# Two-pass MoBA scores from DMA-stacked hi/lo q and k tiles, with the q preparation for the MoBA pairs moved earlier in the head loop

A Trainium2 kernel in raw Bass, reviewed for correctness before it was run.

## The reference

~~~python
import jax, jax.numpy as jnp
from jax import lax
import numpy as np
D_MODEL = 1024
BATCH = 1
SEQ = 512
DEPTH = 1
MLA_HEADS = 8
MLA_NOPE_DIM = 64
MLA_ROPE_DIM = 32
MLA_V_DIM = 64
MLA_Q_RANK = 256
MLA_KV_RANK = 128
MOBA_HEADS = 8
MOBA_HEAD_DIM = 64
MOBA_BLOCK = 256
MOBA_TOPK = 3
MOBA_Q_CHUNK = 32
D_FF = 4 * D_MODEL
ROPE_THETA = 10000.0
NORM_EPS = 1e-6
Q_BLOCK = 128
NEG_INF = -1e30
MLA_WIDTH = MLA_HEADS * MLA_V_DIM
MOBA_WIDTH = MOBA_HEADS * MOBA_HEAD_DIM
MIX_WIDTH = MLA_WIDTH + MOBA_WIDTH
IN_COLS = MLA_Q_RANK + MLA_KV_RANK + MLA_ROPE_DIM + 3 * MOBA_WIDTH
kernel_name = 'hymba_mla_moba_sandwich_layer'
def rms_norm(x, g):
    xf = x.astype(jnp.float32)
    y = xf * lax.rsqrt(jnp.mean(xf * xf, axis=-1, keepdims=True) + NORM_EPS)
    return (y * g.astype(jnp.float32)).astype(x.dtype)
def rope(x, pos):
    half = x.shape[-1] // 2
    inv_freq = 1.0 / (ROPE_THETA ** (jnp.arange(half, dtype=jnp.float32) / half))
    ang = pos.astype(jnp.float32)[:, None] * inv_freq[None, :]
    cos = jnp.cos(ang).astype(x.dtype)
    sin = jnp.sin(ang).astype(x.dtype)
    x1 = x[..., :half]
    x2 = x[..., half:]
    return jnp.concatenate([x1 * cos - x2 * sin, x2 * cos + x1 * sin], axis=-1)
def causal_dense_attention(q, k, v, scale):
    B, H, S, Dq = q.shape
    Dv = v.shape[-1]
    nq = S // Q_BLOCK
    qb = q.reshape(B, H, nq, Q_BLOCK, Dq).transpose(2, 0, 1, 3, 4)
    k_pos = jnp.arange(S)
    def one(args):
        q_blk, start = args
        s = jnp.einsum('bhqd,bhkd->bhqk', q_blk, k).astype(jnp.float32) * scale
        q_pos = start + jnp.arange(Q_BLOCK)
        s = jnp.where(k_pos[None, :] <= q_pos[:, None], s, NEG_INF)
        p = jax.nn.softmax(s, axis=-1).astype(v.dtype)
        return jnp.einsum('bhqk,bhkd->bhqd', p, v)
    out = lax.map(one, (qb, jnp.arange(nq, dtype=jnp.int32) * Q_BLOCK))
    return out.transpose(1, 2, 0, 3, 4).reshape(B, H, S, Dv)
def mla_attention(c_q, c_kv, k_r, q_norm_g, w_q_up, kv_norm_g, w_kv_up, pos):
    B, S, _ = c_q.shape
    q = (rms_norm(c_q, q_norm_g) @ w_q_up).reshape(B, S, MLA_HEADS, MLA_NOPE_DIM + MLA_ROPE_DIM)
    q = q.transpose(0, 2, 1, 3)
    q_nope = q[..., :MLA_NOPE_DIM]
    q_rope = rope(q[..., MLA_NOPE_DIM:], pos)
    kv = (rms_norm(c_kv, kv_norm_g) @ w_kv_up).reshape(B, S, MLA_HEADS, MLA_NOPE_DIM + MLA_V_DIM)
    kv = kv.transpose(0, 2, 1, 3)
    k_nope = kv[..., :MLA_NOPE_DIM]
    v = kv[..., MLA_NOPE_DIM:]
    k_rope = rope(k_r[:, None, :, :], pos)
    k_rope = jnp.broadcast_to(k_rope, (B, MLA_HEADS, S, MLA_ROPE_DIM))
    q_full = jnp.concatenate([q_nope, q_rope], axis=-1)
    k_full = jnp.concatenate([k_nope, k_rope], axis=-1)
    scale = (MLA_NOPE_DIM + MLA_ROPE_DIM) ** -0.5
    return causal_dense_attention(q_full, k_full, v, scale)
def moba_attention(q, k, v):
    B, H, S, D = q.shape
    nb = -(-S // MOBA_BLOCK)
    s_pad = nb * MOBA_BLOCK
    pad = ((0, 0), (0, 0), (0, s_pad - S), (0, 0))
    k_p = jnp.pad(k, pad)
    v_p = jnp.pad(v, pad)
    k_blocks = k_p.reshape(B, H, nb, MOBA_BLOCK, D)
    v_blocks = v_p.reshape(B, H, nb, MOBA_BLOCK, D)
    k_mean = jnp.mean(k_blocks.astype(jnp.float32), axis=3)
    top = min(MOBA_TOPK, nb)
    n_chunks = S // MOBA_Q_CHUNK
    qc = q.reshape(B, H, n_chunks, MOBA_Q_CHUNK, D).transpose(2, 0, 1, 3, 4)
    b_idx = jnp.arange(B)[:, None, None, None]
    h_idx = jnp.arange(H)[None, :, None, None]
    blk_ids = jnp.arange(nb)
    offs = jnp.arange(MOBA_BLOCK)
    scale = D ** -0.5
    def one(args):
        q_blk, start = args
        cur = start // MOBA_BLOCK
        gate = jnp.einsum('bhqd,bhnd->bhqn', q_blk.astype(jnp.float32), k_mean)
        gate = jnp.where(blk_ids < cur, gate, NEG_INF)
        _, sel = lax.top_k(gate, top)
        sel_valid = sel < cur
        k_sel = k_blocks[b_idx, h_idx, sel]
        v_sel = v_blocks[b_idx, h_idx, sel]
        s_sel = jnp.einsum('bhqd,bhqnkd->bhqnk', q_blk, k_sel).astype(jnp.float32) * scale
        s_sel = jnp.where(sel_valid[..., None], s_sel, NEG_INF)
        s_sel = s_sel.reshape(B, H, MOBA_Q_CHUNK, top * MOBA_BLOCK)
        k_own = lax.dynamic_slice_in_dim(k_p, cur * MOBA_BLOCK, MOBA_BLOCK, axis=2)
        v_own = lax.dynamic_slice_in_dim(v_p, cur * MOBA_BLOCK, MOBA_BLOCK, axis=2)
        s_own = jnp.einsum('bhqd,bhkd->bhqk', q_blk, k_own).astype(jnp.float32) * scale
        q_pos = start + jnp.arange(MOBA_Q_CHUNK)
        k_pos = cur * MOBA_BLOCK + offs
        s_own = jnp.where(k_pos[None, :] <= q_pos[:, None], s_own, NEG_INF)
        p = jax.nn.softmax(jnp.concatenate([s_sel, s_own], axis=-1), axis=-1).astype(v.dtype)
        p_sel = p[..., :top * MOBA_BLOCK].reshape(B, H, MOBA_Q_CHUNK, top, MOBA_BLOCK)
        p_own = p[..., top * MOBA_BLOCK:]
        return (jnp.einsum('bhqnk,bhqnkd->bhqd', p_sel, v_sel)
                + jnp.einsum('bhqk,bhkd->bhqd', p_own, v_own))
    out = lax.map(one, (qc, jnp.arange(n_chunks, dtype=jnp.int32) * MOBA_Q_CHUNK))
    return out.transpose(1, 2, 0, 3, 4).reshape(B, H, S, D)
def setup_inputs(seed: int = 0) -> dict:
    key = jax.random.key(seed)
    ks = jax.random.split(key, 14)
    def nrm(k, shape, scale):
        return jax.random.normal(k, shape, jnp.float32) * scale
    def gain(k, n):
        return 1.0 + 0.05 * jax.random.normal(k, (DEPTH, n), jnp.float32)
    return {
        'x': nrm(ks[0], (BATCH, SEQ, D_MODEL), 1.0),
        'attn_pre_g': gain(ks[1], D_MODEL),
        'w_in': nrm(ks[2], (DEPTH, D_MODEL, IN_COLS), D_MODEL ** -0.5),
        'mla_q_norm_g': gain(ks[3], MLA_Q_RANK),
        'w_mla_q_up': nrm(ks[4], (DEPTH, MLA_Q_RANK, MLA_HEADS * (MLA_NOPE_DIM + MLA_ROPE_DIM)), MLA_Q_RANK ** -0.5),
        'mla_kv_norm_g': gain(ks[5], MLA_KV_RANK),
        'w_mla_kv_up': nrm(ks[6], (DEPTH, MLA_KV_RANK, MLA_HEADS * (MLA_NOPE_DIM + MLA_V_DIM)), MLA_KV_RANK ** -0.5),
        'w_out': nrm(ks[7], (DEPTH, MIX_WIDTH, D_MODEL), MIX_WIDTH ** -0.5),
        'attn_post_g': gain(ks[8], D_MODEL),
        'mlp_pre_g': gain(ks[9], D_MODEL),
        'w_up': nrm(ks[10], (DEPTH, D_MODEL, D_FF), D_MODEL ** -0.5),
        'w_down': nrm(ks[11], (DEPTH, D_FF, D_MODEL), D_FF ** -0.5),
        'mlp_post_g': gain(ks[12], D_MODEL),
    }
def reference(x, attn_pre_g, w_in, mla_q_norm_g, w_mla_q_up, mla_kv_norm_g, w_mla_kv_up,
              w_out, attn_post_g, mlp_pre_g, w_up, w_down, mlp_post_g):
    B, S, _ = x.shape
    pos = jnp.arange(S, dtype=jnp.int32)
    s1 = MLA_Q_RANK
    s2 = s1 + MLA_KV_RANK
    s3 = s2 + MLA_ROPE_DIM
    h = x
    for l in range(DEPTH):
        u = rms_norm(h, attn_pre_g[l])
        proj = u @ w_in[l]
        c_q = proj[..., :s1]
        c_kv = proj[..., s1:s2]
        k_r = proj[..., s2:s3]
        moba_qkv = proj[..., s3:].reshape(B, S, 3, MOBA_HEADS, MOBA_HEAD_DIM)
        moba_qkv = moba_qkv.transpose(2, 0, 3, 1, 4)
        mla_o = mla_attention(c_q, c_kv, k_r, mla_q_norm_g[l], w_mla_q_up[l],
                              mla_kv_norm_g[l], w_mla_kv_up[l], pos)
        moba_o = moba_attention(rope(moba_qkv[0], pos), rope(moba_qkv[1], pos), moba_qkv[2])
        mix = jnp.concatenate([
            mla_o.transpose(0, 2, 1, 3).reshape(B, S, MLA_WIDTH),
            moba_o.transpose(0, 2, 1, 3).reshape(B, S, MOBA_WIDTH)], axis=-1)
        h = h + rms_norm(mix @ w_out[l], attn_post_g[l])
        u = rms_norm(h, mlp_pre_g[l])
        a = jnp.square(jax.nn.relu(u @ w_up[l]))
        h = h + rms_norm(a @ w_down[l], mlp_post_g[l])
    return h
_drawn_inputs = setup_inputs
def setup_inputs(seed=0):
    import zlib
    import numpy as np
    out = dict(_drawn_inputs(seed))
    spreads = {}
    factors = {}
    for name, (base, spread) in spreads.items():
        noise = np.random.default_rng([zlib.crc32(name.encode()), seed]).standard_normal(out[name].shape)
        drawn = base * np.exp(spread * noise) if base else spread * noise
        out[name] = __import__('jax').numpy.asarray(drawn.astype(out[name].dtype))
    for name, factor in factors.items():
        out[name] = (out[name] * factor).astype(out[name].dtype)
    return out
~~~

## The kernel before

This version passed the check below.

Parts that the change does not touch are left out, as marked.

~~~python
from contextlib import ExitStack
import concourse.bass as bass
from concourse import mybir
F32 = mybir.dt.float32
F32R = mybir.dt.float32r
BF16 = mybir.dt.bfloat16
ALU = mybir.AluOpType
ACT = mybir.ActivationFunctionType
P = 128
EPS = 1e-6
NEG = -1e30
NOPE, ROPE, VD = 64, 32, 64
HEADS = 8
MOBA_D = 64
TOP = 512
def build(nc, x, attn_pre_g, w_in, mla_q_norm_g, w_mla_q_up, mla_kv_norm_g, w_mla_kv_up, w_out,
          attn_post_g, mlp_pre_g, w_up, w_down, mlp_post_g, rope_table, out):
    S, D = x.shape[1], x.shape[2]
    F = w_up.shape[2]
    QR, KVR = w_mla_q_up.shape[1], w_mla_kv_up.shape[1]
    NT = S // P
    ND = D // P
    NF = F // P
    CA = QR + KVR + ROPE
    HW = HEADS * MOBA_D
    QH = NOPE + ROPE
    CW = 2048
    NH = 2 * HEADS
    SCALE = [float(QH) ** -0.5] * HEADS + [float(MOBA_D) ** -0.5] * HEADS
# ... lines 30 to 38 left out
    sums = nc.dram_tensor("pair_sums", [NF // 2, P, CW], F32, kind="Internal").ap()
    IN_CH = [0, 1, 2, 3, 4, 5, 8, 9]
    Q_CH, KV_CH = 6, 7
    OUT_CH = [10, 11, 12, 13]
    UP_CH = 14
    DOWN_CH = UP_CH + NF // 2
    NO = len(OUT_CH)
    def w_slot(r):
        return 1 - r % 2 if r > KV_CH else r % 2
    GROUP_COLS = [(0, CA), (CA, HW), (CA + HW, HW), (CA + 2 * HW, HW)]
    TRI = NT * (NT + 1) // 2 * P
    with ExitStack() as ctx:
        def sb(name, shape, dt=F32, stack=ctx):
            return stack.enter_context(nc.sbuf_tensor(name, shape, dt))
        def sem(name):
            return ctx.enter_context(nc.semaphore(name))
# ... lines 55 to 71 left out
        s2 = sb("s2", [P, NF // 2, 2 * P])
        raw = [sb(f"w_raw{i}", [P, CW]) for i in range(2)]
        w_hi = [sb(f"w_hi{i}", [P, CW], F32R) for i in range(2)]
        w_lo = [sb(f"w_lo{i}", [P, CW], F32R) for i in range(2)]
        att = ExitStack()
        with ExitStack() as mla:
            cT_hi = sb("cT_hi", [P, 3, S], F32R, stack=mla)
            cT_lo = sb("cT_lo", [P, 3, S], F32R, stack=mla)
            wkv_hi = sb("wkv_hi", [P, HEADS * P], F32R, stack=mla)
            wkv_lo = sb("wkv_lo", [P, HEADS * P], F32R, stack=mla)
            q_nat = sb("q_nat", [P, NT, HEADS * QH], stack=mla)
        wo_hi = [sb(f"wo_hi{i}", [P, CW], F32R, stack=att) for i in range(2)]
        wo_lo = [sb(f"wo_lo{i}", [P, CW], F32R, stack=att) for i in range(2)]
        mq_nat = sb("mq_nat", [P, NT, HW], stack=att)
        mk_nat = sb("mk_nat", [P, NT, HW], stack=att)
        with ExitStack() as start:
            x_sb = sb("x_sb", [P, NT, D], stack=start)
            junk_pre = sb("junk_pre", [P, D], BF16, stack=start)
        v_sb = sb("v_sb", [P, 2, NT, HW], stack=att)
        qT_hi = [sb(f"qT_hi{i}", [P, S], F32R, stack=att) for i in range(2)]
        qT_lo = [sb(f"qT_lo{i}", [P, S], F32R, stack=att) for i in range(2)]
        kT_hi = [sb(f"kT_hi{i}", [P, S], F32R, stack=att) for i in range(2)]
        kT_lo = [sb(f"kT_lo{i}", [P, S], F32R, stack=att) for i in range(2)]
        with ExitStack() as pre:
            lat_g = sb("lat_g", [P, QR + KVR], stack=pre)
            rope_sb = sb("rope_sb", [P, NT, rope_table.shape[1]], stack=pre)
            cn = sb("cn", [P, NT, QR + KVR], stack=pre)
            kr = sb("kr", [P, NT, ROPE], stack=pre)
            krr = sb("krr", [P, NT, ROPE], stack=pre)
            rt1 = sb("rt1", [P, 2, HW], stack=pre)
            rt2 = sb("rt2", [P, 2, HW], stack=pre)
        probs = [sb(f"probs{i}", [P, TRI], stack=att) for i in range(2)]
        pT = [sb(f"pT{i}", [P, TRI], stack=att) for i in range(4)]
        att.close()
        act_sb = sb("act_sb", [P, NF, S])
        h_sb = sb("h_sb", [P, NT, D])
        relu = sb("relu", [P, 2, S])
        c11 = relu
        def u1(t):
            return u1_t[:, TOP * t:TOP * t + TOP]
        def u2(t):
            return s2[:, 2 * t:2 * t + 2, :].rearrange("p a n -> p (a n)")
        def u3(t):
            return s2[:, 2 * t + 4:2 * t + 6, :].rearrange("p a n -> p (a n)")
        a_hi = [sb(f"a_hi{i}", [P, 4, 2 * P], F32R) for i in range(3)]
        a_lo = [sb(f"a_lo{i}", [P, 4, 2 * P], F32R) for i in range(3)]
        post_g = sb("post_g", [P, D])
        with ExitStack() as norms:
            un = sb("un", [P, D], stack=norms)
            junk_post = sb("junk_post", [P, D], BF16, stack=norms)
        stage = [sb("stage0", [P, CW])]
        r_row = sb("r_row", [P, S])
        stage += [sb("stage1", [P, CW])]
        pair14 = sb("pair14", [P, CW])
        raw_more[0] = stage[0]
        ps = [ctx.enter_context(nc.psum_tensor(f"bank{b}", [P, TOP], F32)) for b in range(8)]
# ... lines 128 to 144 left out
        uT_full = sem("uT_full")
        uh = sem("uh")
        ul = sem("ul")
        proj = sem("proj")
        kr_c, krr_ready = sem("kr_c"), sem("krr_ready")
        cn_ready = sem("cn_ready")
        rope_m = sem("rope_m")
        roped = sem("roped")
        cT_full, krT_full = sem("cT_full"), sem("krT_full")
        ch, cl = sem("ch"), sem("cl")
        krh, krl = sem("krh"), sem("krl")
        qup, qup_c, q_roped = sem("qup"), sem("qup_c"), sem("q_roped")
        v_full, v_ready = sem("v_full"), sem("v_ready")
        qT_full, qh, ql = sem("qT_full"), sem("qh"), sem("ql")
        kT_full, kh, kl = sem("kT_full"), sem("kh"), sem("kl")
        s_full, s_nb, s_exp = sem("s_full"), sem("s_nb"), sem("s_exp")
        s_ri, s_norm = sem("s_ri"), sem("s_norm")
        pT_full, p3_ready, p4_ready = sem("pT_full"), sem("p3_ready"), sem("p4_ready")
        p5_ready = sem("p5_ready")
        o_full, oh, ol = sem("o_full"), sem("oh"), sem("ol")
        y_full = sem("y_full")
        y_s = sem("y_s")
        h_ready = sem("h_ready")
        up_full, relu_c, a_ready = sem("up_full"), sem("relu_c"), sem("a_ready")
        rT_full, row_ready = sem("rT_full"), sem("row_ready")
        ah, al = sem("ah"), sem("al")
        pair14_in, raw3_in = sem("pair14_in"), sem("raw3_in")
        stage_in, stage_out = [[sem(f"stage{j}_{d}") for j in range(2)] for d in ("in", "out")]
        stage_sums, last_sums = sem("stage_sums"), sem("last_sums")
        s3_ready, s2_ready, s1_ready, s4_ready = sem("s3_ready"), sem("s2_ready"), sem("s1_ready"), sem("s4_ready")
        dwh, dwl, d_used = sem("dwh"), sem("dwl"), sem("d_used")
# ... lines 176 to 180 left out
        PT_OFF = [0, TOP, 2 * TOP, 2 * TOP - P]
        def slot(i):
            return i % 2 if i < HEADS else (i // 2) % 2
        def before(i):
# ... lines 185 to 187 left out
        def by_kind(w):
            return w[:, :].rearrange("p (k h c) -> p h k c", h=HEADS, k=2)
        def prepared(i):
            return i < NH and (i < HEADS or i % 2 == 0)
        def preps(i):
            return i + 1 if i < HEADS else HEADS + (i - HEADS) // 2 + 1
        def q_bank(i):
# ... lines 195 to 199 left out
        S_AT = [(0, 0), (1, 0), (0, P), (2, 0)]
        S_ORDER = [3, 1, 0, 2]
        PT_AT = [(3, 0), (4, 0), (5, 0), (4, 3 * P)]
        PT_ORDER = [0, 1, 3, 2]
        PT_COPY = [(3, 0, TOP), (4, TOP, TOP), (5, 2 * TOP, 2 * P)]
        PIECE = 512
        OUT_PIECES = {i: [i - 6] for i in range(6, 14)}
# ... lines 207 to 213 left out
        NDOWN = N1 + N2 + N3
        LAST_ORDER = (2, 3, 0, 1)
# ... lines 216 to 227 left out
        KEPT = {N1 + N2 - 3: stage[1], N1 + N2 - 2: pair14}
# ... lines 229 to 238 left out
        def _(sp):
            def chunk(r, src, n):
                if r - 2 in OUT_CH:
                    sp.wait_ge(wo_ready, OUT_CH.index(r - 2) + 1)
                elif r >= 2:
                    sp.wait_ge(w_ready, r - 1)
                k = src.shape[1]
                dst = raw[r % 2][:, 0:n].rearrange("p (k n) -> p k n", k=k)
                sp.dma_start(dst, src).then_inc(raw_in[r % 2], 16)
            def in_chunk(i):
                g, part = i // 2, i % 2
                c0, n = GROUP_COLS[g]
                chunk(IN_CH[i], w_in_v[:, 4 * part:4 * part + 4, c0:c0 + n], 4 * n)
            def x_half(t, b):
                w = slice(TOP * b, TOP * b + TOP)
# ... lines 254 to 259 left out
                x_half(t, 0)
            x_half(0, 1)
            in_chunk(1)
            for t in range(1, NT):
                x_half(t, 1)
            sp.dma_start(rope_sb[:, :, :], rope_table.rearrange("(t p) c -> p t c", p=P)).then_inc(tab_in, 16)
            sp.dma_start(lat_g[:, 0:QR], mla_q_norm_g.to_broadcast([P, QR])).then_inc(lat_in, 16)
            sp.dma_start(lat_g[:, QR:], mla_kv_norm_g.to_broadcast([P, KVR])).then_inc(lat_in, 16)
            for i in range(2, 6):
                in_chunk(i)
            sp.dma_start(g_up[:, :], mlp_pre_g[0].rearrange("(k p) -> p k", p=P), allow_slow_non_contiguous=True).then_inc(g_up_in, 16)
            chunk(Q_CH, w_q_v, 2 * HEADS * QH)
            chunk(KV_CH, w_mla_kv_up.rearrange("o p n -> p o n"), HEADS * P)
            in_chunk(6)
            in_chunk(7)
            for i, r in enumerate(OUT_CH):
                chunk(r, w_out_v[:, 2 * i:2 * i + 2, :], CW)
            sp.wait_ge(o_full, NH // 2)
            for t in range(NT):
                sp.dma_start(h_sb[:, t, :], x_v[t]).then_inc(h_in[t], 16)
            sp.dma_start(post_g[:, :], attn_post_g.to_broadcast([P, D])).then_inc(g_post_in, 16)
            for j in range(2):
                chunk(UP_CH + j, w_up_v[:, :, 256 * j:256 * j + 256], CW)
            def load_pair(j, n):
                sp.dma_start(stage[j][:, :].rearrange("p (k n) -> p k n", k=2),
                             w_down_v[:, bass.ds(n * 2, 2), :]).then_inc(stage_in[j], 16)
            def store_sums(j, n):
                sp.dma_start(sums[bass.ds(n, 1)].rearrange("o p n -> p (o n)"), stage[j][:, :]).then_inc(stage_out[j], 16)
            def up_load(i, j):
                sp.wait_ge(w_ready, i * 2 + (UP_CH + j - 1 - NO))
                sp.dma_start(raw[j][:, :].rearrange("p (k n) -> p k n", k=ND),
                             w_up_v[:, :, bass.ds(i * 512 + j * 256, 256)]).then_inc(raw_in[j], 16)
# ... lines 292 to 296 left out
            def down_chunk(c):
                if c < 2:
                    sp.wait_ge(w_ready, DOWN_CH + c - 1 - NO)
                elif c == 3:
                    sp.wait_ge(up_full, NF)
                elif c > 3:
                    sp.wait_ge(dwl, c - 3)
                if c < N1:
                    src, n = w_down_v[:, 4 * c:4 * c + 4, 0:TOP], 4
                elif c < N1 + N2:
                    q = c - N1
                    src, n = (sums[q], 0) if q < N2 - 1 else (w_down_v[:, 2 * q:2 * q + 2, :], 2)
# ... lines 309 to 342 left out
        def _(pool):
# ... lines 344 to 354 left out
            def step(ins):
                own[0] += 1
                ins.then_inc(pool_step, 1)
                pool.wait_ge(pool_step, own[0])
            def rms(norm, t, n, n_sq, parts=1, by=None):
                s = stat[:, norm, t, :]
                add = EPS
# ... lines 362 to 414 left out
        def _(act):
            act.dma_start(g_in[:, :], attn_pre_g[0].rearrange("(k p) -> p k", p=P), allow_slow_non_contiguous=True).then_inc(g_in_in, 16)
            SLOT_LEFT = {2: (w_used, 1), 3: (proj, NT), 4: (w_used, 2), 5: (proj, 2 * NT), 6: (w_used, 3),
                         8: (proj, 3 * NT), 9: (qup, 2 * NT), 10: (w_used, 4), 11: (proj, 4 * NT),
# ... lines 419 to 485 left out
            for i in range(2):
                hi_part(kT_hi[i][NOPE:QH, :], ps[3][0:ROPE, :]).then_inc(krh, 1)
            in_hi(5)
            arrived(Q_CH)
            hi_part(w_hi[Q_CH % 2][:, 0:2 * HEADS * QH], raw[Q_CH % 2][:, 0:2 * HEADS * QH]).then_inc(wh_ready, 1)
            arrived(KV_CH)
            hi_part(by_kind(wkv_hi), by_head(raw[KV_CH % 2])).then_inc(wh_ready, 1)
            in_hi(6)
            for n in range(2 * NT):
                act.wait_ge(qup, n + 1)
                nc.scalar.copy(q_nat[:, n // 2, 4 * QH * (n % 2):4 * QH * (n % 2 + 1)],
                               ps[n][:, 0:4 * QH]).then_inc(qup_c, 1)
            for t in range(NT):
                act.wait_ge(v_full, t + 1)
                hi_part(v_sb[:, 0, t, :], ps[t][:, :]).then_inc(v_ready, 1)
            in_hi(7)
            def q_part(i):
                if prepared(i):
                    act.wait_ge(qT_full, preps(i))
                    if i >= 2:
                        act.wait_ge(s_full, 3 * (before(i) + 1))
                    rows = QH if i < HEADS else P
                    hi_part(qT_hi[slot(i)][0:rows, :], ps[q_bank(i)][0:rows, :]).then_inc(qh, 1)
            def k_part(i):
                if prepared(i):
                    act.wait_ge(kT_full, k_preps(i))
                    if i >= 2:
                        act.wait_ge(s_full, 3 * (before(i) + 1))
                    r0, rows = (NOPE * (i % 2), NOPE) if i < HEADS else (0, P)
                    hi_part(kT_hi[slot(i)][0:rows, :], ps[k_bank(i)][r0:r0 + rows, :]).then_inc(kh, 1)
            def exps(i, tiles):
                if i >= 2:
                    act.wait_ge(pT_full, 3 * (i - 1))
# ... lines 519 to 526 left out
            def p_part(i, n):
                if (n == 0 or i < HEADS) and 0 <= i < NH:
                    if n == 0 and i >= 4:
                        act.wait_ge(o_full, (i - 4) // 2 + 1)
                    b, to, w = PT_COPY[n]
                    act.wait_ge(pT_full, 3 * i + n + 1)
                    nc.scalar.copy(pT[i % 4][:, to:to + w], ps[b][:, 0:w]).then_inc((p3_ready, None, p5_ready)[n], 1)
            def o_part(m):
                act.wait_ge(o_full, m + 1)
                hi_part(uT_hi[:, m, :], ps[6][:, :]).then_inc(oh, 1)
            def out_piece(n):
                per = CW // PIECE
                c, w = n // per, slice(PIECE * (n % per), PIECE * (n % per) + PIECE)
                if n % per == 0:
                    arrived(OUT_CH[c])
                hi = w_hi[w_slot(OUT_CH[c])] if c < 2 else wo_hi[c - 2]
                hi_part(hi[:, w], raw[OUT_CH[c] % 2][:, w]).then_inc(wo_hi_ready, 1)
            for i in (0, 1):
                q_part(i)
                k_part(i)
            exps(0, S_ORDER)
            for t in range(NT):
                if t == 3:
                    q_part(2)
                    exps(1, S_ORDER[:1])
                    k_part(2)
                    exps(1, S_ORDER[1:])
                act.wait_ge(proj, 3 * NT + t + 1)
                hi_part(v_sb[:, 1, t, :], ps[4 + t][:, :], stat[:, 0, t, 3:4]).then_inc(v_ready, 1)
            p_part(0, 0)
            p_part(0, 2)
            for i in range(1, NH + 2):
                if i >= 2:
                    p_part(i - 1, 0)
                k_part(i + 2)
                if i >= 5 and i % 2:
                    o_part((i - 5) // 2)
                for n in OUT_PIECES.get(i, []):
                    out_piece(n)
                if i >= 2:
                    p_part(i - 1, 2)
                if i + 1 < NH:
                    exps(i + 1, S_ORDER[:1])
                q_part(i + 2)
                if i + 1 < NH:
                    exps(i + 1, S_ORDER[1:])
            o_part(NH // 2 - 1)
            for n in range(8, 16):
                out_piece(n)
            def mlp_hi(j, r):
                act.wait_ge(raw_in[j], (r - j) * 8 + 16)
                for k in range(ND):
                    w = slice(256 * k, 256 * k + 256)
                    last = hi_part(w_hi[1 - j][:, w], raw[j][:, w], g_up[:, k:k + 1])
                last.then_inc(wh_ready, 1)
            act.wait_ge(g_up_in, 16)
            for j in range(2):
                act.wait_ge(*SLOT_LEFT[UP_CH + j])
                mlp_hi(j, UP_CH + j)
            def y_squares(norm, n, t, scale=1.0):
                for b in range(2):
                    act.wait_ge(y_full, 2 * n + b + 1)
# ... lines 589 to 598 left out
            def down_w_hi(c):
# ... lines 600 to 602 left out
                if c == 1:
                    act.wait_ge(up_full, NF)
                elif c >= 2:
                    act.wait_ge(d_used, c - 1)
                for w in (slice(0, CW // 2), slice(CW // 2, CW)):
                    hi_part(w_hi[1 - c % 2][:, w], d_raw(c)[:, w]).then_inc(dwh, 1)
            def down_a_hi(c):
# ... lines 610 to 625 left out
                last.then_inc(ah, 1)
            def activation(i, tile):
                act.wait_ge(relu_c, i * 4 + (tile + 1))
                nc.scalar.activation(act_sb[:, bass.ds(i * 4 + tile, 1), :], relu[:, tile % 2:tile % 2 + 1, :],
                                     ACT.Square).then_inc(a_ready, 1)
            def up_step(i, first=False, last=False):
                for j in range(2):
                    if not (first and j == 0):
# ... lines 634 to 670 left out
        def _(dve):
# ... lines 672 to 756 left out
            for i in range(2):
                lo_part(kT_lo[i][NOPE:QH, :], ps[3][0:ROPE, :], kT_hi[i][NOPE:QH, :]).then_inc(krl, 1)
            in_lo(5)
            dve.wait_ge(wh_ready, Q_CH + 1)
# ... lines 761 to 781 left out
            in_lo(7)
            def maxes(i, tiles):
                for t in tiles:
                    n = S_ORDER.index(t)
                    b, c = S_AT[t]
                    dve.wait_ge(s_full, 3 * i + min(n + 1, 3))
                    if i >= 2:
                        dve.wait_ge(s_exp, NT * (i - 2) + n + 1)
# ... lines 790 to 793 left out
            def inverse_sums(i):
                for n, w in enumerate((slice(3, 4), slice(0, 3))):
# ... lines 796 to 798 left out
                    nc.vector.reciprocal(rs[:, i % 2, w], rs[:, i % 2, w]).then_inc(s_ri, 1)
            def q_part(i):
                if prepared(i):
                    dve.wait_ge(qh, preps(i))
                    rows = QH if i < HEADS else P
                    s = slot(i)
                    lo_part(qT_lo[s][0:rows, :], ps[q_bank(i)][0:rows, :], qT_hi[s][0:rows, :]).then_inc(ql, 1)
            def k_part(i):
                if prepared(i):
                    dve.wait_ge(kh, preps(i))
                    r0, rows = (NOPE * (i % 2), NOPE) if i < HEADS else (0, P)
                    s = slot(i)
                    lo_part(kT_lo[s][0:rows, :], ps[k_bank(i)][r0:r0 + rows, :], kT_hi[s][0:rows, :]).then_inc(kl, 1)
            def p_part(i, n):
                if (n == 1 or i >= HEADS) and 0 <= i < NH:
# ... lines 814 to 816 left out
                    dve.wait_ge(pT_full, 3 * i + n + 1)
                    nc.vector.tensor_copy(pT[i % 4][:, to:to + w], ps[b][:, 0:w]).then_inc((None, p4_ready, p5_ready)[n], 1)
            def o_part(m):
                dve.wait_ge(oh, m + 1)
                lo_part(uT_lo[:, m, :], ps[6][:, :], uT_hi[:, m, :]).then_inc(ol, 1)
            for i in (0, 1):
                q_part(i)
                k_part(i)
            maxes(0, S_ORDER)
            inverse_sums(0)
            for t in range(NT):
                if t == 3:
                    maxes(1, S_ORDER[:1])
                    q_part(2)
                    maxes(1, S_ORDER[1:])
                    k_part(2)
            inverse_sums(1)
            p_part(0, 1)
            def out_piece(n):
                per = CW // PIECE
                c, w = n // per, slice(PIECE * (n % per), PIECE * (n % per) + PIECE)
                dve.wait_ge(wo_hi_ready, n + 1)
                last = lo_part(wo_lo[c - 2][:, w], raw[c % 2][:, w], wo_hi[c - 2][:, w])
                if n % per == per - 1:
                    last.then_inc(wo_ready, 1)
            for i in range(1, NH + 2):
                if 2 <= i < NH:
                    inverse_sums(i)
                if i >= 2:
                    p_part(i - 1, 1)
                if i + 1 < NH:
                    maxes(i + 1, S_ORDER[:1])
                if i >= 2:
                    p_part(i - 1, 2)
                k_part(i + 2)
                if i >= 5 and i % 2:
                    o_part((i - 5) // 2)
                if i + 1 < NH:
                    maxes(i + 1, S_ORDER[1:])
                q_part(i + 2)
            o_part(NH // 2 - 1)
            for n in range(8, 16):
                out_piece(n)
            def mlp_lo(j, r):
                dve.wait_ge(wh_ready, r + (1 - NO))
                for k in range(ND):
                    w = slice(256 * k, 256 * k + 256)
                    last = lo_scaled(w_lo[1 - j][:, w], raw[j][:, w], g_up[:, k:k + 1], w_hi[1 - j][:, w])
                last.then_inc(w_ready, 1)
            for j in range(2):
                mlp_lo(j, UP_CH + j)
            halves = [0]
            def scaled(norm, t, y, n_sq, n_rstd, n_g):
                dve.wait_ge(g_post_in, n_g)
                for b in range(2):
                    w = slice(TOP * b, TOP * b + TOP)
                    if halves[0] >= 2:
                        dve.wait_ge(h_ready, halves[0] - 1)
                    halves[0] += 1
                    dve.wait_ge(sq, n_sq + b)
                    nc.vector.tensor_tensor(un[:, w], y(t, b), post_g[:, w], ALU.mult).then_inc(y_s, 1)
                dve.wait_ge(rstd, n_rstd)
                for b in range(2):
                    w = slice(TOP * b, TOP * b + TOP)
                    dve.wait_ge(y_s, halves[0] - 1 + b)
                    nc.vector.scalar_tensor_tensor(out=h_sb[:, t, w], in0=un[:, w], scalar=stat[:, norm, t, 3:4],
                                                   in1=h_sb[:, t, w], op0=ALU.mult, op1=ALU.add).then_inc(h_ready, 1)
# ... lines 884 to 894 left out
            def down_a_lo(c):
# ... lines 896 to 908 left out
                last.then_inc(al, 1)
            def up_step(i, first=False, last=False):
                for j in range(2):
                    if not (first and j == 0):
# ... lines 913 to 916 left out
                    for m in range(2):
# ... lines 918 to 920 left out
                        nc.vector.scalar_tensor_tensor(out=relu[:, m, :], in0=ps[2 * j + m][:, :], scalar=0.0,
                                                       in1=r_row[:, :], op0=ALU.max, op1=ALU.mult).then_inc(relu_c, 1)
                        if m == 0 and not (first and j == 0):
                            difference(i, j - 1)
                            block_sums(i, j - 1, last and j == 1)
            def difference(i, j):
                dve.wait_ge(a_ready, i * 4 + (2 * j + 1))
                a = act_sb[:, bass.ds(i * 4 + 2 * j, 1), :]
                nc.vector.tensor_tensor(a[:, :, 2 * P:], a[:, :, 0:2 * P], a[:, :, 2 * P:], ALU.subtract).then_inc(s3_ready, 1)
            def block_sums(i, j, kept=False):
                b11, b12, b21, b22 = ((pair14 if kept else stage[j % 2])[:, TOP * q:TOP * q + TOP] for q in range(4))
                if kept:
# ... lines 933 to 975 left out
            def scaled_y(t, n):
                for b in range(2):
# ... lines 978 to 981 left out
                    nc.vector.tensor_tensor(un[:, w], y_half(t, b), post_g[:, w], ALU.mult).then_inc(y_s, 1)
            def residual(t, n, halves, ready):
                dve.wait_ge(rstd, 5 * NT + n + 1)
                for b in range(2):
# ... lines 986 to 1040 left out
        def _(pe):
            def mm3(out, lh, ll, rh, rl, start, stop):
                nc.tensor.matmul(out, lh, rh, start=start, stop=False)
                nc.tensor.matmul(out, lh, rl, start=False, stop=False)
# ... lines 1045 to 1099 left out
            for t in range(NT):
                last = nc.tensor.transpose(ps[3][0:ROPE, P * t:P * t + P], krr[:, t, :], ident[:, :])
            last.then_inc(krT_full, 1)
            group(2, lambda part, t: part == 0 and pe.wait_ge(rope_m, t + 1))
# ... lines 1104 to 1106 left out
            for n in range(2 * NT):
# ... lines 1108 to 1110 left out
                for k in range(2):
                    w = slice(HEADS * QH * k + 4 * QH * hf, HEADS * QH * k + 4 * QH * (hf + 1))
                    last = mm3(ps[n][:, 0:4 * QH], cT_hi[:, k, P * t:P * t + P], cT_lo[:, k, P * t:P * t + P],
                               w_hi[Q_CH % 2][:, w], w_lo[Q_CH % 2][:, w], k == 0, k == 1)
                last.then_inc(qup, 1)
            pe.wait_ge(w_ready, KV_CH + 1)
            wv_hi, wv_lo = wkv_hi[:, HEADS * NOPE:], wkv_lo[:, HEADS * NOPE:]
            for t in range(NT):
                pe.wait_ge(qup_c, t + 1)
                last = mm3(ps[t][:, :], cT_hi[:, 2, P * t:P * t + P],
                           cT_lo[:, 2, P * t:P * t + P], wv_hi, wv_lo, True, True)
                last.then_inc(v_full, 1)
            def q_prep(i):
                if prepared(i):
                    if i == 0:
                        pe.wait_ge(v_ready, NT)
                        pe.wait_ge(q_roped, NT)
                    elif i >= 3:
                        pe.wait_ge(p5_ready, i - 2)
                    if i == HEADS:
                        pe.wait_ge(roped, 2 * NT)
                    b, rows = q_bank(i), QH if i < HEADS else P
                    src, c0 = (q_nat, QH * i) if i < HEADS else (mq_nat, MOBA_D * (i - HEADS))
                    for t in range(NT):
                        last = nc.tensor.transpose(ps[b][0:rows, P * t:P * t + P], src[:, t, c0:c0 + rows], ident[:, :])
                    last.then_inc(qT_full, 1)
            def k_prep(i):
                if i % 2 == 0 and i < NH:
                    b = k_bank(i)
                    if i in (2, 4):
                        pe.wait_ge(v_ready, NT + (3 if i == 2 else 4))
                    elif i > 4:
                        pe.wait_ge(kl, i if i <= HEADS else preps(i) - 1)
                    if i < HEADS:
                        w = slice(NOPE * i, NOPE * i + 2 * NOPE)
                        last = mm3(ps[b][:, :], wkv_hi[:, w], wkv_lo[:, w], cT_hi[:, 2, :], cT_lo[:, 2, :], True, True)
                    else:
                        c0 = MOBA_D * (i - HEADS)
                        for t in range(NT):
                            last = nc.tensor.transpose(ps[b][:, P * t:P * t + P], mk_nat[:, t, c0:c0 + P], ident[:, :])
                    last.then_inc(kT_full, 1)
            def scores(i, tiles=range(NT)):
                if 0 in tiles:
                    pe.wait_ge(kl, 2 if i == 0 else preps(i))
                    pe.wait_ge(ql, preps(i))
                s, r = slot(i), slice(0, QH)
                if i >= HEADS:
                    r = slice(MOBA_D * (i % 2), MOBA_D * (i % 2) + MOBA_D)
                for n in tiles:
                    t = S_ORDER[n]
                    b, c = S_AT[t]
                    if i >= 1:
                        pe.wait_ge(s_exp, NT * (i - 1) + (n + 1 if n < 2 else NT))
                    w, tok = P * (t + 1), slice(P * t, P * t + P)
                    last = mm3(ps[b][:, c:c + w], qT_hi[s][r, tok], qT_lo[s][r, tok], kT_hi[s][r, 0:w], kT_lo[s][r, 0:w],
                               True, True)
                    if n != 2:
                        last.then_inc(s_full, 1)
            def before_values(part, t):
                if part == 0:
                    pe.wait_ge(qup_c, NT + t + 1)
                elif t == 0:
                    for i in (0, 1):
                        q_prep(i)
                        k_prep(i)
                elif t == 2:
                    scores(0)
                elif t == 3:
                    q_prep(2)
                    scores(1)
                    k_prep(2)
            group(3, before_values)
            def probs_T(i, tiles):
                if tiles[0] == 0:
                    pe.wait_ge(s_norm, NT * (i + 1))
                for k in tiles:
                    b, c = PT_AT[k]
                    if i == 0 and k == 0:
                        pe.wait_ge(ql, 3)
                        pe.wait_ge(v_ready, NT + 2)
                    if i >= 1 and k < 3:
                        pe.wait_ge((p3_ready, p4_ready, p5_ready)[k], i)
                    if i >= 1 and k == 2:
                        pe.wait_ge(ql, preps(max(j for j in range(min(i + 3, NH)) if prepared(j))))
                    for t in range(k, NT):
                        last = nc.tensor.transpose(ps[b][:, c + P * (t - k):c + P * (t - k) + P],
                                                   probs[i % 2][:, p_off(t) + P * k:p_off(t) + P * k + P], ident[:, :])
                    if k != 1:
                        last.then_inc(pT_full, 1)
            def weighted(m, tiles):
                if 0 in tiles:
                    pe.wait_ge(p3_ready, 2 * m + 2)
                    if m >= 1:
                        pe.wait_ge(ol, m)
                if 1 in tiles:
                    pe.wait_ge(p4_ready, 2 * m + 2)
                    pe.wait_ge(p5_ready, 2 * m + 2)
                for k in tiles:
                    w = slice(PT_OFF[k], PT_OFF[k] + P * (NT - k))
                    for i in (2 * m, 2 * m + 1):
                        r0, vc = VD * (i % 2), slice(VD * (i % HEADS), VD * (i % HEADS) + VD)
                        last = nc.tensor.matmul(ps[6][r0:r0 + VD, P * k:TOP], v_sb[:, i // HEADS, k, vc], pT[i % 4][:, w],
                                                start=k == 0, stop=k == NT - 1)
                if tiles[-1] == NT - 1:
                    last.then_inc(o_full, 1)
            def out_rows(t, b, c, kk):
                tok, k = slice(P * t, P * t + P), 2 * c + kk
                s = w_slot(OUT_CH[c])
                hi, lo = (w_hi[s], w_lo[s]) if c < 2 else (wo_hi[c - 2], wo_lo[c - 2])
                w = slice(D * kk + TOP * b, D * kk + TOP * b + TOP)
                return mm3(ps[2 * t + b][:, :], uT_hi[:, k, tok], uT_lo[:, k, tok], hi[:, w], lo[:, w], k == 0, k == ND - 1)
            def out_tile(t, c):
                for kk in range(2):
                    for b in range(2):
                        last = out_rows(t, b, c, kk)
                return last
            def out_early(c):
                pe.wait_ge(wo_ready, c + 1)
                pe.wait_ge(s_exp, NT * NH)
                pe.wait_ge(ol, 2 * (c + 1))
                out_tile(0, c)
            probs_T(0, PT_ORDER)
            for i in range(1, NH + 2):
                if i == NH:
                    out_early(0)
                if 2 <= i <= NH:
                    probs_T(i - 1, PT_ORDER[:3])
                if i + 1 < NH:
                    scores(i + 1, (0,))
                if 2 <= i <= NH:
                    probs_T(i - 1, PT_ORDER[3:])
                if i + 1 < NH:
                    scores(i + 1, (1, 2, 3))
                q_prep(i + 2)
                if i == NH + 1:
                    out_early(1)
                if i >= 3 and i % 2:
                    weighted(i // 2 - 1, [0])
                if i >= 4 and i % 2 == 0:
                    weighted(i // 2 - 2, [1, 2, 3])
                k_prep(i + 3)
            weighted(NH // 2 - 1, [1, 2, 3])
            for c in range(2):
                for t in range(1, NT):
                    if c == 0 and t == NT - 1:
                        pe.wait_ge(ol, NH // 2)
                    last = out_tile(t, c)
                last.then_inc(w_used, 1)
            pe.wait_ge(wo_ready, NO)
            for t in range(NT):
# ... lines 1261 to 1265 left out
                if t >= 1:
                    pe.wait_ge(h_ready, 2 * t)
                    transposes(h_sb, t - 1)
            def up_block(bank, j, m, tok):
                for k in range(ND):
                    w = slice(256 * k + P * m, 256 * k + P * m + P)
                    last = mm3(ps[bank][:, tok], w_hi[1 - j][:, w], w_lo[1 - j][:, w], uT_hi[:, k, tok], uT_lo[:, k, tok],
                               k == 0, k == ND - 1)
                return last
            A, B = slice(0, 2 * P), slice(2 * P, 4 * P)
# ... lines 1276 to 1346 left out
NAMES = ["x", "attn_pre_g", "w_in", "mla_q_norm_g", "w_mla_q_up", "mla_kv_norm_g", "w_mla_kv_up", "w_out",
         "attn_post_g", "mlp_pre_g", "w_up", "w_down", "mlp_post_g"]
def kernel(**inputs):
# ... lines 1350 to 1355 left out
    args = [nc.dram_tensor(f"in_{name}", a.shape, mybir.dt.from_np(a.dtype), kind="ExternalInput").ap()
            for name, a in arrays.items()]
    out = nc.dram_tensor("out", arrays["x"].shape, F32, kind="ExternalOutput").ap()
# ... lines 1359 to 1362 left out
~~~

## The change

For the MoBA heads the contraction is only 64 rows deep, so the split-precision score product can place q_hi and q_lo on the two halves of the 128 partitions. It then needs two matmuls instead of three: the stacked q against k_hi repeated twice, and against k_lo repeated twice. SBUF-to-SBUF DMAs on the SP queue build the stacked tiles, double buffered by pair. The q transposes and splits of each MoBA pair are moved earlier in the loop so that the copies have time to land before the scores.

~~~diff
--- before.py
+++ after.py
@@ -101,8 +101,9 @@
             rt1 = sb("rt1", [P, 2, HW], stack=pre)
             rt2 = sb("rt2", [P, 2, HW], stack=pre)
         probs = [sb(f"probs{i}", [P, TRI], stack=att) for i in range(2)]
         pT = [sb(f"pT{i}", [P, TRI], stack=att) for i in range(4)]
+        q_stack, k_hi2, k_lo2 = [[sb(f"{n}{j}", [P, 2, S], F32R, stack=att) for j in range(2)] for n in ("q_stack", "k_hi_twice", "k_lo_twice")]
         att.close()
         act_sb = sb("act_sb", [P, NF, S])
         h_sb = sb("h_sb", [P, NT, D])
         relu = sb("relu", [P, 2, S])
@@ -156,8 +157,9 @@
         qup, qup_c, q_roped = sem("qup"), sem("qup_c"), sem("q_roped")
         v_full, v_ready = sem("v_full"), sem("v_ready")
         qT_full, qh, ql = sem("qT_full"), sem("qh"), sem("ql")
         kT_full, kh, kl = sem("kT_full"), sem("kh"), sem("kl")
+        stacked = sem("stacked")
         s_full, s_nb, s_exp = sem("s_full"), sem("s_nb"), sem("s_exp")
         s_ri, s_norm = sem("s_ri"), sem("s_norm")
         pT_full, p3_ready, p4_ready = sem("pT_full"), sem("p3_ready"), sem("p4_ready")
         p5_ready = sem("p5_ready")
@@ -271,10 +273,30 @@
             chunk(Q_CH, w_q_v, 2 * HEADS * QH)
             chunk(KV_CH, w_mla_kv_up.rearrange("o p n -> p o n"), HEADS * P)
             in_chunk(6)
             in_chunk(7)
-            for i, r in enumerate(OUT_CH):
-                chunk(r, w_out_v[:, 2 * i:2 * i + 2, :], CW)
+            def out_chunk(i):
+                chunk(OUT_CH[i], w_out_v[:, 2 * i:2 * i + 2, :], CW)
+            def stack(m):
+                s, d = slot(2 * m), m % 2
+                halves = (slice(0, MOBA_D), slice(MOBA_D, P))
+                def copies(tile, parts):
+                    for h in range(2):
+                        for n in range(2):
+                            sp.dma_start(tile[halves[n], h, :].bitcast(F32), parts[n][halves[h], :].bitcast(F32)).then_inc(stacked, 16)
+                if m >= HEADS // 2 + 2:
+                    sp.wait_ge(s_full, 3 * (2 * m - 2))
+                sp.wait_ge(ql, preps(2 * m))
+                copies(q_stack[d], (qT_hi[s], qT_lo[s]))
+                sp.wait_ge(kl, preps(2 * m))
+                copies(k_hi2[d], (kT_hi[s], kT_hi[s]))
+                copies(k_lo2[d], (kT_lo[s], kT_lo[s]))
+            out_chunk(0)
+            out_chunk(1)
+            for m in range(HEADS // 2, HEADS):
+                stack(m)
+                if m >= HEADS - 2:
+                    out_chunk(m - HEADS + 4)
             sp.wait_ge(o_full, NH // 2)
             for t in range(NT):
                 sp.dma_start(h_sb[:, t, :], x_v[t]).then_inc(h_in[t], 16)
             sp.dma_start(post_g[:, :], attn_post_g.to_broadcast([P, D])).then_inc(g_post_in, 16)
@@ -555,8 +577,10 @@
                 hi_part(v_sb[:, 1, t, :], ps[4 + t][:, :], stat[:, 0, t, 3:4]).then_inc(v_ready, 1)
             p_part(0, 0)
             p_part(0, 2)
             for i in range(1, NH + 2):
+                if i == HEADS - 2:
+                    q_part(HEADS)
                 if i >= 2:
                     p_part(i - 1, 0)
                 k_part(i + 2)
                 if i >= 5 and i % 2:
@@ -566,11 +590,14 @@
                 if i >= 2:
                     p_part(i - 1, 2)
                 if i + 1 < NH:
                     exps(i + 1, S_ORDER[:1])
-                q_part(i + 2)
+                if i + 2 < HEADS:
+                    q_part(i + 2)
                 if i + 1 < NH:
                     exps(i + 1, S_ORDER[1:])
+                if i + 3 > HEADS:
+                    q_part(i + 3)
             o_part(NH // 2 - 1)
             for n in range(8, 16):
                 out_piece(n)
             def mlp_hi(j, r):
@@ -843,8 +870,10 @@
                 if 2 <= i < NH:
                     inverse_sums(i)
                 if i >= 2:
                     p_part(i - 1, 1)
+                if i == HEADS - 2:
+                    q_part(HEADS)
                 if i + 1 < NH:
                     maxes(i + 1, S_ORDER[:1])
                 if i >= 2:
                     p_part(i - 1, 2)
@@ -852,9 +881,12 @@
                 if i >= 5 and i % 2:
                     o_part((i - 5) // 2)
                 if i + 1 < NH:
                     maxes(i + 1, S_ORDER[1:])
-                q_part(i + 2)
+                if i + 2 < HEADS:
+                    q_part(i + 2)
+                if i + 3 > HEADS:
+                    q_part(i + 3)
             o_part(NH // 2 - 1)
             for n in range(8, 16):
                 out_piece(n)
             def mlp_lo(j, r):
@@ -1125,9 +1157,9 @@
                     if i == 0:
                         pe.wait_ge(v_ready, NT)
                         pe.wait_ge(q_roped, NT)
                     elif i >= 3:
-                        pe.wait_ge(p5_ready, i - 2)
+                        pe.wait_ge(p5_ready, i - 2 if i < HEADS else i - 3)
                     if i == HEADS:
                         pe.wait_ge(roped, 2 * NT)
                     b, rows = q_bank(i), QH if i < HEADS else P
                     src, c0 = (q_nat, QH * i) if i < HEADS else (mq_nat, MOBA_D * (i - HEADS))
@@ -1149,22 +1181,28 @@
                         for t in range(NT):
                             last = nc.tensor.transpose(ps[b][:, P * t:P * t + P], mk_nat[:, t, c0:c0 + P], ident[:, :])
                     last.then_inc(kT_full, 1)
             def scores(i, tiles=range(NT)):
-                if 0 in tiles:
+                s, r = slot(i), slice(0, QH)
+                if 0 in tiles and i < HEADS:
                     pe.wait_ge(kl, 2 if i == 0 else preps(i))
                     pe.wait_ge(ql, preps(i))
-                s, r = slot(i), slice(0, QH)
-                if i >= HEADS:
-                    r = slice(MOBA_D * (i % 2), MOBA_D * (i % 2) + MOBA_D)
+                elif 0 in tiles:
+                    pe.wait_ge(stacked, 16 * 12 * (i // 2 - HEADS // 2 + 1))
                 for n in tiles:
                     t = S_ORDER[n]
                     b, c = S_AT[t]
                     if i >= 1:
                         pe.wait_ge(s_exp, NT * (i - 1) + (n + 1 if n < 2 else NT))
                     w, tok = P * (t + 1), slice(P * t, P * t + P)
-                    last = mm3(ps[b][:, c:c + w], qT_hi[s][r, tok], qT_lo[s][r, tok], kT_hi[s][r, 0:w], kT_lo[s][r, 0:w],
-                               True, True)
+                    if i < HEADS:
+                        last = mm3(ps[b][:, c:c + w], qT_hi[s][r, tok], qT_lo[s][r, tok], kT_hi[s][r, 0:w], kT_lo[s][r, 0:w],
+                                   True, True)
+                    else:
+                        d, h = i // 2 % 2, i % 2
+                        nc.tensor.matmul(ps[b][:, c:c + w], q_stack[d][:, h, tok], k_hi2[d][:, h, 0:w], start=True, stop=False)
+                        last = nc.tensor.matmul(ps[b][:, c:c + w], q_stack[d][:, h, tok], k_lo2[d][:, h, 0:w],
+                                                start=False, stop=True)
                     if n != 2:
                         last.then_inc(s_full, 1)
             def before_values(part, t):
                 if part == 0:
@@ -1190,9 +1228,9 @@
                         pe.wait_ge(v_ready, NT + 2)
                     if i >= 1 and k < 3:
                         pe.wait_ge((p3_ready, p4_ready, p5_ready)[k], i)
                     if i >= 1 and k == 2:
-                        pe.wait_ge(ql, preps(max(j for j in range(min(i + 3, NH)) if prepared(j))))
+                        pe.wait_ge(ql, preps(i + 2 if i < HEADS - 3 else HEADS if i < HEADS - 1 else min((i - 1) // 2 * 2 + 4, NH - 2)))
                     for t in range(k, NT):
                         last = nc.tensor.transpose(ps[b][:, c + P * (t - k):c + P * (t - k) + P],
                                                    probs[i % 2][:, p_off(t) + P * k:p_off(t) + P * k + P], ident[:, :])
                     if k != 1:
@@ -1232,17 +1270,22 @@
             probs_T(0, PT_ORDER)
             for i in range(1, NH + 2):
                 if i == NH:
                     out_early(0)
+                if i == HEADS - 2:
+                    q_prep(HEADS)
                 if 2 <= i <= NH:
                     probs_T(i - 1, PT_ORDER[:3])
                 if i + 1 < NH:
                     scores(i + 1, (0,))
                 if 2 <= i <= NH:
                     probs_T(i - 1, PT_ORDER[3:])
                 if i + 1 < NH:
                     scores(i + 1, (1, 2, 3))
-                q_prep(i + 2)
+                if i + 2 < HEADS:
+                    q_prep(i + 2)
+                elif i + 3 > HEADS:
+                    q_prep(i + 3)
                 if i == NH + 1:
                     out_early(1)
                 if i >= 3 and i % 2:
                     weighted(i // 2 - 1, [0])
~~~

## The check

The check is the build for the chip, then a run in the instruction-level simulator with its race detector on. The run must end, and the outputs must be finite and agree with the reference within bounds. The ways it can end:

A. it passes
B. a data race: two accesses to the same memory (SBUF, PSUM or DRAM) that nothing orders, a PSUM bank conflict among them
C. a semaphore race: a wait that different increments can meet, or an increment or clear that is not ordered with a wait and can change what the wait sees
D. deadlock or hang: instructions wait on each other for ever, whether the build finds the cycle, the simulator stops, or the run times out
E. NaN or inf turns up in an output or on the way
F. wrong values: finite, but they differ from the reference by more than the check allows
G. a read of memory that was never written or still holds another tile's data, or an access out of bounds
H. the build refuses the kernel: no space, an operand or instruction that the hardware rules do not allow, or a check of the builder such as low-precision accumulation
I. the chip stops the program with an error

## The review, before the run

**SBUF space.** The six new tiles take 4 KiB per partition each, 24 KiB in all. By the visible shapes the `att` region grows from about 110 to 134 KiB. The later region (`act_sb` to `pair14`) takes about 138 KiB, so the peak does not rise. The new tiles lie under `post_g`, `un`, `junk_post`, `stage`, `r_row` and `pair14`. SP loads there only after `sp.wait_ge(o_full, NH // 2)`, and the `un`, `junk_post` and `r_row` writes follow the out-projection, so all scores are done. Safe.

**`stacked` counts.** Each `stack(m)` issues 3 × 4 DMAs, adding 192. `scores(8)` waits for 192, `scores(10)` for 384, and so on. Increments of the next pair cannot meet an earlier wait. `stack(5)` needs `ql` at 10, hence `q_prep(10)`, which PE issues at the end of trip 7, after the `scores(8)` wait. Pairs 6 and 7 behave alike. Safe.

**Stack tile reuse.** `stack(6)` waits `s_full` ≥ 30, so heads 8 and 9 have finished reading buffer 0. `stack(7)` waits for 36. The source slots `qT_*`/`kT_*` are rewritten only after `s_full` passes the previous pair, whose scores followed the copies. Safe if the hidden `before` gives 9 for 12 and 11 for 14.

**Layout and numerics.** `q_stack[d][:, h]` holds hi in rows 0–63 and lo in rows 64–127 of head h, and both k tiles repeat the same rows. The two matmuls give all four partial products, one more than before. The DMA bitcasts both sides to F32, so there is no cast on the hardware queue. A builder rule about f32r producers is a small risk.

**SP order.** `out_chunk(2)` after `stack(6)` waits `wo_ready` ≥ 1, which follows ACT piece 3 in trip 9. `stack(7)` is needed only in trip 13. No cycle found.

**Bank 5.** The body of `q_bank` is hidden. From i = 3 on, q must use bank 5. `q_prep` waits on `p5_ready`, `probs_T` with k == 2 waits on `ql`, and the other banks belong to scores (0–2), probability transposes (3, 4), output (6) and k (7). A q transpose fills all 512 columns.

The new `probs_T` expression checks out: j = 4 → q 6, j = 5 and 6 → q 8, j = 7 and 8 → q 10, j = 9 → q 12. This protects q data from the next probability transpose.

It does not protect one q preparation from the next. In the old order, `probs_T(5, [2])` and `scores(7, (0,))` stood between `q_prep(7)` and `q_prep(8)`, and both waited `ql` ≥ 8. Now `q_prep(7)` ends the score work of trip 5, and `if i == HEADS - 2: q_prep(HEADS)` opens trip 6.

The PE waits between the two are:
- `weighted(1, [0])`: `p3_ready` ≥ 4 and `ol` ≥ 1.
- `k_prep(8)`: `kl` ≥ 8.
- `q_prep(8)`: `p5_ready` ≥ 8 − 3 = 5 and `roped` ≥ 8.

None covers the reads of q 7:
- In trip 5 ACT runs `k_part(7)`, `p_part(4, 2)` (the fifth `p5_ready`), `exps(6, S_ORDER[:1])`, then `q_part(7)`.
- DVE runs `k_part(7)` (the eighth `kl`), `o_part(0)`, three `maxes`, then `q_part(7)`.

Every semaphore PE waits on is raised before `q_part(7)` on either engine. PE may therefore write q 8 into `ps[5]` while ACT's `hi_part` and DVE's `lo_part` for head 7 have still to read it. By the order of work this is also likely in time, since PE has only the two matmuls of `weighted(1, [0])` and four k transposes to run after `ol` reaches 1. The Trainium skill's "PSUM — Partial Sum Buffer" page says different engines must be kept apart per bank and quadrant.

A wait for `ql` ≥ preps(7) = 8 before `q_prep(HEADS)` would close it. Later preparations (10, 12, 14) each follow a `probs_T` k == 2 wait on the preceding q, so they are ordered.

Least trusted place: `q_prep(HEADS)` at the top of trip 6 against `q_part(7)` on bank 5. If no race were reported, head 7 would get wrong q values.

Chances: A 8%, B 78%, C 2%, D 3%, E 1%, F 3%, G 1%, H 3%, I 1%.

Forecast: B

## The result

The version failed with a data race.

~~~text
PsumBankConflict: PSUM bank conflict (core 0): PE WRITE(bank5) and the earlier Activation READ(bank5) both use PSUM bank 5, partitions 0-31, and nothing orders them: the earlier instruction is Activation instruction #132 and engine PE is only synchronized with Activation instructions through #130. Two engines may not access one 2048-byte PSUM bank within the same 32-partition quadrant at the same time, reads included and whether or not their bytes overlap (here partitions 0-95 on Activation and 0-127 on PE): the bank is one single-ported RAM per partition and the hardware does not arbitrate. On trn2 the NEFF runs to completion and NRT reports TRAINIUM_NC_ERROR_TYPE_PSUM_COLLISION (NRT_EXEC_COMPLETED_WITH_ERR, code 1004), a colliding read can return corrupted data and a colliding Activation or DVE write is mostly dropped; measured for every pairing of a PE write, an Activation read or write and a DVE read or write in one block, clean across quadrants and across banks. Order the two with a semaphore wait, or put them on different banks. (neuron-cc's scheduler fences such pairs, in a pass concourse does not run; Tile serializes the accesses to each PSUM bank.)
Prior Instruction I-910 : ACT Activation wait:S[s_full]>=18 out=[dt.float32r@qT_hi1_set:[[512, 96], [1, 512]]] in=[dt.float32@bank5_set:[[512, 96], [1, 512]], 0, 1, 0] func=ActivationFunctionType.Copy  update:S[qh]++1
Current Instruction I-3607 :  PE Matmult wait:S[roped]>=8 out=[dt.float32@bank5_set:[[512, 128], [1, 128]]] in=[dt.float32@ident_set:[[128, 128], [1, 128]], dt.float32@mq_nat_set:[[2048, 128], [1, 128]]] start_tensor_calc=True stop_tensor_calc=True is_transpose=True tile_size=(128, 128) tile_position=(0, 0) 
~~~

## The repair

A later version passed the same check. Against the failing version:

~~~diff
--- before.py
+++ after.py
@@ -572,22 +572,22 @@
                     q_part(2)
                     exps(1, S_ORDER[:1])
                     k_part(2)
                     exps(1, S_ORDER[1:])
                 act.wait_ge(proj, 3 * NT + t + 1)
                 hi_part(v_sb[:, 1, t, :], ps[4 + t][:, :], stat[:, 0, t, 3:4]).then_inc(v_ready, 1)
             p_part(0, 0)
             p_part(0, 2)
             for i in range(1, NH + 2):
+                if i >= 2:
+                    p_part(i - 1, 0)
                 if i == HEADS - 2:
                     q_part(HEADS)
-                if i >= 2:
-                    p_part(i - 1, 0)
                 k_part(i + 2)
                 if i >= 5 and i % 2:
                     o_part((i - 5) // 2)
                 for n in OUT_PIECES.get(i, []):
                     out_piece(n)
                 if i >= 2:
                     p_part(i - 1, 2)
                 if i + 1 < NH:
                     exps(i + 1, S_ORDER[:1])
@@ -1151,18 +1151,21 @@
                 pe.wait_ge(qup_c, t + 1)
                 last = mm3(ps[t][:, :], cT_hi[:, 2, P * t:P * t + P],
                            cT_lo[:, 2, P * t:P * t + P], wv_hi, wv_lo, True, True)
                 last.then_inc(v_full, 1)
             def q_prep(i):
                 if prepared(i):
                     if i == 0:
                         pe.wait_ge(v_ready, NT)
                         pe.wait_ge(q_roped, NT)
+                    elif i == HEADS:
+                        pe.wait_ge(p5_ready, HEADS - 3)
+                        pe.wait_ge(ql, preps(HEADS - 1))
                     elif i >= 3:
                         pe.wait_ge(p5_ready, i - 2 if i < HEADS else i - 3)
                     if i == HEADS:
                         pe.wait_ge(roped, 2 * NT)
                     b, rows = q_bank(i), QH if i < HEADS else P
                     src, c0 = (q_nat, QH * i) if i < HEADS else (mq_nat, MOBA_D * (i - HEADS))
                     for t in range(NT):
                         last = nc.tensor.transpose(ps[b][0:rows, P * t:P * t + P], src[:, t, c0:c0 + rows], ident[:, :])
                     last.then_inc(qT_full, 1)
@@ -1265,28 +1268,30 @@
             def out_early(c):
                 pe.wait_ge(wo_ready, c + 1)
                 pe.wait_ge(s_exp, NT * NH)
                 pe.wait_ge(ol, 2 * (c + 1))
                 out_tile(0, c)
             probs_T(0, PT_ORDER)
             for i in range(1, NH + 2):
                 if i == NH:
                     out_early(0)
-                if i == HEADS - 2:
-                    q_prep(HEADS)
                 if 2 <= i <= NH:
                     probs_T(i - 1, PT_ORDER[:3])
                 if i + 1 < NH:
                     scores(i + 1, (0,))
-                if 2 <= i <= NH:
+                if i == HEADS - 2:
+                    q_prep(HEADS)
+                elif 2 <= i <= NH:
                     probs_T(i - 1, PT_ORDER[3:])
                 if i + 1 < NH:
                     scores(i + 1, (1, 2, 3))
+                if i == HEADS - 2:
+                    probs_T(i - 1, PT_ORDER[3:])
                 if i + 2 < HEADS:
                     q_prep(i + 2)
                 elif i + 3 > HEADS:
                     q_prep(i + 3)
                 if i == NH + 1:
                     out_early(1)
                 if i >= 3 and i % 2:
                     weighted(i // 2 - 1, [0])
                 if i >= 4 and i % 2 == 0:
~~~

## Which parts matter

Each of these was run through the same check:

- only the part of the repair at lines 581 to 584 (from `if i == HEADS - 2:`) of the failing version: failed with a data race, as before
- only the part of the repair at lines 1160 to 1160 (from `elif i >= 3:`) of the failing version: passed the check
- only the part of the repair at lines 1274 to 1275 (from `if i == HEADS - 2:`) of the failing version: deadlocked ("DeadlockException: Deadlock detected! / simulate(): machine quiescent with 40 timeline(s) still parked — deadlock: /   core 0 I-1880: parked on SemWait { wait: SyncWait { sync_type: semaphore, id: 154, ant_name: Some("qh"), wait_mode: sem_ge_imm, wait_value: Some(9), wait_reg: None }, receive_overhead_ns: 7 }")
- only the part of the repair at lines 1280 to 1280 (from `if 2 <= i <= NH:`) of the failing version: failed with a data race, as before
- only the part of the repair at lines 1284 to 1284 (from `if i + 2 < HEADS:`) of the failing version: failed with a data race, as before

## Why

**The cause.** Bank 5 holds the q transposes of head 7 and then those of head 8, and nothing orders the second write after the reads of the first. The change opens PE's trip 6 with

`if i == HEADS - 2:` / `q_prep(HEADS)`

and relaxes the wait inside `q_prep` to `pe.wait_ge(p5_ready, i - 2 if i < HEADS else i - 3)`, which is 5 for head 8.

**The two instructions in the message.** The earlier one is an ACT copy from `bank5_set` into `qT_hi1_set`, 96 rows, with `wait:S[s_full]>=18` and an update of `qh`. That fits `hi_part` in ACT's `q_part(7)`: slot 1, `QH` = 96 rows, and 18 = 3 × 6. The later one is a PE transpose of `mq_nat` into bank 5 with `wait:S[roped]>=8`, which is `q_prep(8)`.

**Order of events.** PE issues `q_prep(7)` in trip 5, followed by `weighted(1, [0])` and `k_prep(8)`, and then `q_prep(8)` at the top of trip 6. Its waits in between are `p3_ready` ≥ 4, `ol` ≥ 1, `kl` ≥ 8, `p5_ready` ≥ 5 and `roped` ≥ 8.

In trip 5 ACT runs `p_part(4, 2)`, `exps(6, S_ORDER[:1])` and `q_part(7)`, in that order. The fifth `p5_ready` comes from `p_part(4, 2)`, before the read of q 7. The message's #130 against #132 fits this, with one exp between. DVE's `q_part(7)` likewise follows its eighth `kl`.

**Why the old order was safe.** `q_prep(8)` stood after the scores of trip 6. The `probs_T(5, ...)` wait and the `scores(7, (0,))` wait came before it, and both required `ql` ≥ 8. The old `p5_ready` ≥ 6 also came after ACT's `q_part(7)`, because `p_part(5, 2)` runs in trip 6. The move stepped over the first two, and the `- 3` dropped the third. Keeping 6 at the new place would block PE, because the sixth `p5_ready` needs `probs_T(5, ...)`, which now comes later (not run).

**What removes it.** The part at line 1160 passed alone. It adds, for `i == HEADS`,

`pe.wait_ge(ql, preps(HEADS - 1))`

which is `ql` ≥ 8. The eighth `ql` is raised by DVE's `lo_part` for head 7, and DVE reached it only after `dve.wait_ge(qh, preps(i))` ≥ 8, which ACT's copy raised. One wait therefore covers both readers. It is a real ordering and a cure. In the same branch, `p5_ready` stays at `HEADS - 3` = 5, as it was.

**What does not remove it.**
- The ACT reorder of `p_part(i - 1, 0)` and `q_part(HEADS)` leaves the race when run alone.
- The parts at 1280 and 1284, each alone, leave the early `q_prep(HEADS)` in place and race as before.
- The part at 1274 alone deletes the only `q_prep(8)`. Trip 5 still prepares head 7, and trip 6 only offers the unprepared head 9. In code order ACT's `q_part(8)` then waits for a ninth `qT_full`. DVE's `q_part(8)` waits for `qh` ≥ 9, the wait named in the deadlock. PE's `probs_T(5, [2])` waits for `ql` ≥ 9 before any later `q_prep`.

**What is not settled.** In the full repair the moved call comes after `scores(7, (0,))`, whose `ql` ≥ 8 wait would by itself order bank 5. The three PE moves together without line 1160 were not run. The tool named only the ACT read; the unordered DVE read follows from the code alone.

## On a chip

Yes, this could do harm on a chip: the Trainium skill's "PSUM — Partial Sum Buffer" page says a TensorE write and a ScalarE read of one bank and quadrant at the same time raise `PSUM_COLLISION` (status 1004), and the reader mostly gets wrong data. Even without an exact overlap, the code lets PE overwrite q of head 7 before ACT and DVE have read it. How often the timing would bring them together is not shown.

## The review in hindsight

The review was right on both the letter and the place. The deciding step was to list every PE wait between `q_prep(7)` and the moved `q_prep(8)`, and then find where each of those semaphores is raised in ACT's and DVE's trip 5: "Every semaphore PE waits on is raised before `q_part(7)` on either engine." The tool's #130 and #132 agree with that order, and the message confirms the inference that q uses bank 5.

Its proposed wait, `ql` ≥ preps(7) = 8, is the line that passed alone. Its judgement that the preparations for heads 10, 12 and 14 are ordered is consistent with that run, in which no other race appeared.

One link was left out. The review lists `p5_ready` ≥ 8 − 3 = 5 but does not say that the old value of 6 came after ACT's `q_part(7)`. The relaxed count was therefore part of the loss, not only the new position.

## What to carry to other kernels

When a PSUM write is moved earlier in an unrolled loop, list the waits it used to sit behind and check which of them also ordered the previous readers of that bank. A wait placed for another purpose, such as the one in front of `scores`, may have been one of the guards. When a wait count is lowered to fit the new place, find the instruction that raises the new count and see whether it comes before or after the last read of the bank on every reading engine. Here one wait on `ql` covered both engines, because DVE's read of the bank had itself waited for the `qh` that ACT's read raised; check that such a link exists before relying on a single wait.
